# A change to a kernel

A Trainium2 kernel in raw Bass. Each change is traced through the code before it is run; then its result is given, and at the end why.

## The inputs

From the reference program:

~~~python
D_MODEL = 1024
BATCH = 1
SEQ = 512
DEPTH = 2
DEC_BATCH = 1
DEC_SEQ = 1024
PAST_LEN = 128
EPS = 1e-6
N_EVEN = (DEPTH + 1) // 2
N_ODD = DEPTH // 2
W_A = D_MODEL
S5_GROUP = 16
S5_GROUPS = W_A // S5_GROUP
S5_STATE = 64
MLA_HEADS = D_MODEL // 128
MLA_NOPE = 128
MLA_ROPE = 64
MLA_V = 128
W_B = MLA_HEADS * MLA_V
Q_LORA = (3 * D_MODEL) // 8
KV_LORA = D_MODEL // 4
ROPE_THETA = 10000.0
Q_BLOCK = 128
MLA_SCALE = (MLA_NOPE + MLA_ROPE) ** -0.5
W_C = D_MODEL
MLSTM_HEADS = 4
MLSTM_DH = W_C // MLSTM_HEADS
CONV_WIDTH = 3
CONV_PAD = CONV_WIDTH // 2
W_D = D_MODEL
GLA_HEADS = 4
GLA_DK_TOTAL = W_D // 2
GLA_DK = GLA_DK_TOTAL // GLA_HEADS
GLA_DV = W_D // GLA_HEADS
GATE_RANK = 16
GATE_TAU = 16.0
CHUNK = 64
EVEN_SPLITS = (W_A, W_A, Q_LORA, KV_LORA, MLA_ROPE, W_B)
IN_EVEN = sum(EVEN_SPLITS)
ODD_SPLITS = (W_C, W_C, W_C, W_C, 4 * MLSTM_HEADS, GLA_DK_TOTAL, GLA_DK_TOTAL, W_D, W_D, 2 * GATE_RANK)
IN_ODD = sum(ODD_SPLITS)
F32 = jnp.float32
~~~

The reference program's inputs, by name, type and shape:

~~~text
x_prompt: float32 [1, 512, 1024]
x_sample: float32 [1, 1024, 1024]
pre_norm: float32 [2, 1024]
post_norm: float32 [2, 1024]
e_w_in: float32 [1, 1024, 3776]
e_lam_re: float32 [1, 2, 64, 64]
e_lam_im: float32 [1, 2, 64, 64]
e_log_dt: float32 [1, 2, 64]
e_b_re: float32 [1, 2, 64, 64, 16]
e_b_im: float32 [1, 2, 64, 64, 16]
e_c_re: float32 [1, 2, 64, 16, 64]
e_c_im: float32 [1, 2, 64, 16, 64]
e_d_skip: float32 [1, 1024]
e_w_glu: float32 [1, 1024, 1024]
e_q_norm: float32 [1, 384]
e_w_uq: float32 [1, 384, 1536]
e_kv_norm: float32 [1, 256]
e_w_ukv: float32 [1, 256, 2048]
e_w_out: float32 [1, 2048, 1024]
o_w_in: float32 [1, 1024, 7216]
o_conv_w: float32 [1, 3, 1024]
o_conv_b: float32 [1, 1024]
o_w_q: float32 [1, 4, 256, 256]
o_w_k: float32 [1, 4, 256, 256]
o_gate_b: float32 [1, 16]
o_c_norm: float32 [1, 1024]
o_w_gate2: float32 [1, 2, 16, 512]
o_gate2_b: float32 [1, 2, 512]
o_d_norm: float32 [1, 1024]
o_w_out: float32 [1, 2048, 1024]
~~~

## The kernel

This version passes the check below. Parts that the changes do not touch are left out, as marked.

~~~python
from contextlib import ExitStack
import math
import numpy as np
import concourse.bass as bass
from concourse import mybir
F32 = mybir.dt.float32
F32R = mybir.dt.float32r
ALU = mybir.AluOpType
ACT = mybir.ActivationFunctionType
AX_X = mybir.AxisListType.X
AX_XY = mybir.AxisListType.XY
P = 128
D = 1024
KT = D // P
LP, LS = 512, 1024
T = LP + LS
NT = T // P
# ... lines 18 to 27 left out
CH = 8
NCS, NCP = LS // CH, LP // CH
IN_ODD = 7216
O_U, O_V, O_O, O_Z, O_G, O_Q, O_K, O_VD, O_ZD, O_LR = 0, 1024, 2048, 3072, 4096, 4112, 4624, 5136, 6160, 7184
MH, MD = 4, 256
GH, GK, GV = 4, 128, 256
def bc(ap, dim, n):
    a = ap.unsqueeze(dim)
    shape = list(a.shape)
    shape[dim] = n
    return a.broadcast_to(shape)
class Stage:
# ... lines 40 to 49 left out
    def runs(self):
        out = []
        for n in sorted(x.num for x in self.sems):
            if out and n == sum(out[-1]):
                out[-1][1] += 1
            else:
                out.append([n, 1])
# ... lines 57 to 62 stand in the diff
        self.sems.append(self.ctx.enter_context(self.nc.semaphore(f"{self.tag}_{name}")))
        return self.sems[-1]
    def block(self):
        return self.nc.Block()
# ... lines 67 to 75 left out
class GluStart:
# ... lines 77 to 79 left out
    def __init__(self, nc, d, outer):
        self.d = d
        self.w = d["e_w_glu"].rearrange("(k g c) n -> k c g n", g=8, c=GC)
        with Stage(nc, "gw") as s:
            s.sb("ahead", [P, 35 * D + 64])
# ... lines 85 to 106 left out
class AttentionStart:
    KC = 5
    def __init__(self, nc, outer):
        with Stage(nc, "aw") as s:
            s.sb("ahead", [P, 35 * D + 64])
# ... lines 112 to 120 left out
def even_front(nc, d, after):
# ... lines 122 to 124 left out
    NC = NCS + NCP
# ... lines 126 to 152 left out
    with Stage(nc, "ef") as s:
        hhi = s.sb("hhi", [P, KT, T], F32R)
        hlo = s.sb("hlo", [P, KT, T], F32R)
# ... lines 156 to 158 left out
        stage = [s.sb(f"stage{k}", [P, 512]) for k in range(4)]
        ident = s.sb("ident", [P, P])
# ... lines 161 to 176 left out
        area = s.sb("area", [P, 36 * NC + 1024 + 2304 + 1024])
        top = [0]
        def take(n):
            top[0] += n
            return area[:, top[0] - n:top[0]]
# ... lines 182 to 189 left out
        xt = [area[:, u * D:(u + 1) * D] for u in range(4)]
        hf = [area[:, (4 + u) * D:(5 + u) * D] for u in range(2)]
        sq = area[:, 6 * D:7 * D]
        pbase = 36 * NC + 1024
        small = area[:, pbase:pbase + 15 * Q].rearrange("p (k q) -> p k q", k=15)
        pt = [area[:, pbase + (15 + 4 * k) * Q:pbase + (19 + 4 * k) * Q].rearrange("p (k q) -> p k q", k=4) for k in range(4)]
        pw = [area[:, 9 * x * Q:9 * (x + 1) * Q].rearrange("p (k q) -> p k q", k=9) for x in range(2)]
        pc = [area[:, (18 + 8 * x) * Q:(26 + 8 * x) * Q].rearrange("p (k q) -> p k q", k=8) for x in range(2)]
        ring = [s.ps(f"ring{k}", [P, 512]) for k in range(3)]
# ... lines 199 to 203 left out
        after.bank = pb
        const_in, s5_in, warm_set, warm_done = (s.sem(x) for x in ("const_in", "s5_in", "warm_set", "warm_done"))
# ... lines 206 to 222 left out
        with s.block() as block:
            @block.sync
            def _(sp):
# ... lines 226 to 260 left out
                def lag_load(b):
# ... lines 262 to 264 left out
                    for t in range(CH):
                        at = (CH - 1 - t) * GC
                        sp.dma_start(wt[t * GC:(t + 1) * GC, :, :],
                                     d["lagrow"][4 * b:4 * b + 4, :, at:at + TC].rearrange("g c n -> c g n")).then_inc(wt_in, 16)
                w_load(0)
                x_load(0)
                sp.dma_start(ident[:, :], d["ident"][:, :]).then_inc(const_in, 16)
                sp.dma_start(gcol[:, :], d["pre_col"][0]).then_inc(const_in, 16)
# ... lines 273 to 314 left out
            def _(pool):
# ... lines 316 to 321 left out
                def decay(b):
                    if b:
                        pool.wait_ge(scan_done, 2 * b)
                    for dr, at in ((0, (1, NCP, NCP + 1, NC)), (1, (1, NCS, NCS + 1, NC))):
                        for lo, hi in (at[0:2], at[2:4]):
# ... lines 327 to 358 left out
            def _(act):
# ... lines 360 to 378 left out
                def store(x):
                    n = place[x]
                    src = stage[n % 4]
# ... lines 382 to 410 left out
                def evac(x):
# ... lines 412 to 414 left out
                    if x[0] == "y":
                        act.wait_ge(y_mm, x[1] + 1)
                        act.activation(stage[n % 4][:, 0:2 * NC], pb[x[1] % 2][:, 0:2 * NC], ACT.Gelu_apprx_tanh).then_inc(evac_done, 1)
                    else:
                        act.wait_ge(grp_done, x[1] + 1)
                        func = ACT.Silu if tiles[order[x[1]][0]][0] in ("za", "zb") else ACT.Copy
                        act.activation(stage[n % 4][:, :], ring[x[1] % 3][:, :], func).then_inc(evac_done, 1)
                    if n:
                        store(outs[n - 1])
                def lag_copy(b):
# ... lines 425 to 427 left out
                    for to, dr, at in ((slice(0, 8), 1, slice(0, TC)), (slice(8, 15), 0, slice(GC, TC))):
                        act.activation(rows[:, to, :].rearrange("p l c -> p (l c)"), pk[64 * dr:64 * dr + 64, at], ACT.Copy).then_inc(row_copy, 1)
# ... lines 430 to 432 left out
                act.wait_ge(const_in, 32)
# ... lines 434 to 502 left out
            def _(dve):
# ... lines 504 to 527 left out
                dve.wait_ge(const_in, 32)
# ... lines 529 to 540 left out
                link(tt(ident4[:, :], ident[0:4 * GC, 0:GC], ident[0:4 * GC, GC:2 * GC], ALU.add))
                for k in (2, 3):
                    link(tt(ident4[:, :], ident4[:, :], ident[0:4 * GC, k * GC:(k + 1) * GC], ALU.add))
# ... lines 544 to 564 left out
                def powers(tab, spans):
                    link(dve.memset(tab[0][:, 0:1, :], 1.0))
                    link(dve.memset(tab[1][:, 0:1, :], 0.0))
                    for n in spans:
                        for lo in range(0, n, 4):
                            m = min(4, n - lo, tab[0].shape[1] - 1 - n - lo)
# ... lines 571 to 645 left out
                def turns(b):
# ... lines 647 to 649 left out
                    for dr in range(2):
                        at = slice(NCP, NC) if dr == 0 else slice(0, NCS)
# ... lines 652 to 654 left out
                        out = [tn[:, x, dr, :, at] for x in range(2)]
# ... lines 656 to 752 left out
            def _(pe):
                def flip(i):
# ... lines 755 to 757 left out
                    for k in range(KT):
                        mm = pe.transpose(tp[i % 2][:, k * P:(k + 1) * P], xt[i % 4][:, k * P:(k + 1) * P], ident[:, :])
                    mm.then_inc(tp_done, 1)
                def group(n):
# ... lines 762 to 767 left out
                    out = ring[n % 3][:, :]
# ... lines 769 to 784 left out
                def lag(b):
# ... lines 786 to 790 left out
                    for x in range(2):
                        for dr in range(2):
                            for j in range(2):
                                at = 64 * dr + 32 * j
# ... lines 795 to 813 left out
                def chunk_out(b):
# ... lines 815 to 819 left out
                    for j in range(2):
# ... lines 821 to 823 left out
                        for x in range(2):
                            for dr in range(2):
                                at = GC * (1 - dr)
# ... lines 827 to 833 left out
                pe.wait_ge(const_in, 32)
# ... lines 835 to 873 left out
def glu(nc, d, start, after):
# ... lines 875 to 879 left out
    with Stage(nc, "gl") as s:
# ... lines 881 to 886 left out
        w1raw = s.sb("wraw1", [P, KT, W256])
# ... lines 888 to 890 left out
        s.sb("gap", [P, 424])
# ... lines 892 to 894 left out
        ring = [s.ps(f"ring{k}", [P, 512]) for k in range(4)]
# ... lines 896 to 915 left out
        with s.block() as block:
            @block.sync
            def _(sp):
# ... lines 919 to 943 left out
                for g in range(4, TG):
# ... lines 945 to 955 left out
                    if g == TG - 2:
# ... lines 957 to 961 left out
                        for x in range(2):
                            sp.dma_start(after.pos[:, x, :], d["rope_fm"][x][:, LP:T]).then_inc(after.pos_in, 16)
# ... lines 964 to 986 left out
            def _(act):
# ... lines 988 to 1009 left out
                def gate(g):
# ... lines 1011 to 1013 left out
                    act.activation(sg[g % 2][:, :], start.bank[g] if g < 2 else ring[g % 4][:, :], ACT.Sigmoid).then_inc(sg_done, 1)
# ... lines 1015 to 1081 left out
            def _(pe):
# ... lines 1083 to 1108 left out
                for g in range(NG, TG):
# ... lines 1110 to 1116 left out
                    for f in range(KT):
                        pe.matmul(ring[g % 4][:, :], whi[u][:, f, wc], ghi[c][:, f, :], start=(f == 0), stop=False)
                        pe.matmul(ring[g % 4][:, :], whi[u][:, f, wc], glo[c][:, f, :], start=False, stop=False)
                        mm = pe.matmul(ring[g % 4][:, :], wlo[u][:, f, wc], ghi[c][:, f, :], start=False,
                                       stop=(f == KT - 1))
                    mm.then_inc(grp_done, 1)
def attention(nc, d, ahead, start):
# ... lines 1124 to 1165 left out
    with Stage(nc, "at") as s:
        chi, clo = s.sb("chi", [P, KC, T], F32R), s.sb("clo", [P, KC, T], F32R)
# ... lines 1168 to 1170 left out
        assert ahead.bytes <= 4 * (2 * KC * T + 2 * KC * P + 3 * 4 * VD)
        ident = s.sb("ident", [P, P])
        st = [s.sb(f"st{u}", [P, 4]) for u in range(3)]
        idr = s.sb("idr", [P, P], F32R)
        qnh, qnl, qr, knh, knl, krh, krl = (s.sb(x, [P, T], F32R) for x in ("qnh", "qnl", "qr", "knh", "knl", "krh", "krl"))
# ... lines 1176 to 1178 left out
        s.sb("gap", [P, 32])
        cf, pos, pos_in = start.cf, start.pos, start.pos_in
        with Stage(nc, "ap") as o_:
            o_.sb("latents", [P, 2, KC, 512])
            kr2 = o_.sb("kr2", [P, 2, T])
# ... lines 1184 to 1188 left out
        with Stage(nc, "ay") as y_:
            y_.sb("skip", [P, T + 6 * 256])
            pr = [y_.sb(f"pr{u}", [P, LS]) for u in range(3)]
        qrr = s.sb("qrr", [P, T])
# ... lines 1193 to 1197 left out
        ring = [s.ps(f"ring{u}", [P, 512]) for u in range(3)]
        o = s.ps("o", [P, 512])
        r2 = [sc[1][:, 512:1024], o[:, :]]
        const_in, third_in, rope_set, over, warm_done = (s.sem(x) for x in ("const_in", "third_in", "rope_set", "over", "warm_done"))
# ... lines 1202 to 1238 left out
        with s.block() as block:
            @block.sync
            def _(sp):
# ... lines 1242 to 1247 left out
                def value_weights(p):
# ... lines 1249 to 1251 left out
                    for j in range(2):
                        at = (2 * (2 * p + j) + 1) * P
                        sp.dma_start(vraw[:, :, j, :], wkv[:, :, at:at + P]).then_inc(vw_in, 16)
                def rope_weights(p):
# ... lines 1256 to 1258 left out
                    for x in range(2):
                        for a in range(2):
                            at = 64 * x + 32 * a
                            sp.dma_start(rraw[p % 2][:, :, at:at + 32], wr[p, x, a]).then_inc(rw_in[p % 2], 16)
# ... lines 1263 to 1266 left out
                def query_rope(h):
# ... lines 1268 to 1270 left out
                    for x in range(2):
                        at = h // 2 * P + 64 * x + 32 * (h % 2)
                        for a in range(2):
                            sp.dma_start(qrr[64 * a + 32 * x:64 * a + 32 * x + 32, :], d["qr"][at:at + 32, :]).then_inc(qr_in, 16)
# ... lines 1275 to 1290 left out
                sp.dma_start(ident[:, :], d["ident"][:, :]).then_inc(const_in, 16)
# ... lines 1292 to 1309 left out
                for n in range(STEPS + 6):
# ... lines 1311 to 1321 left out
                    if n == STEPS - 6:
                        sp.wait_ge(pj_mm, len(made))
                        for i in range(2):
                            ahead.load(sp, i)
# ... lines 1326 to 1328 left out
            def _(pool):
# ... lines 1330 to 1359 left out
                def query_split(h, long):
                    t = slice(LP, T) if long else slice(0, LP)
# ... lines 1362 to 1397 left out
            def _(act):
# ... lines 1399 to 1421 left out
                def rope_swap(x):
# ... lines 1423 to 1426 left out
                    for a in range(2):
                        of, to = slice(64 * (1 - a), 64 * (2 - a)), slice(64 * a, 64 * (a + 1))
                        act.activation(r2[i % 2][to, :], ring[slot[x] % 3][of, :], ACT.Copy, scale=sign[of, :]).then_inc(swap_done, 1)
                def project_high(x):
                    act.wait_ge(pj_mm, made[x])
                    act.wait_ge(*reader(x))
                    act.activation(target(x, True), ring[slot[x] % 3][:, :], ACT.Copy).then_inc(ph_done, 1)
# ... lines 1434 to 1444 left out
                def turned_high(n, g):
# ... lines 1446 to 1449 left out
                    act.activation(pth[m % 2][:, 4 * g:4 * g + 4, n % 2, :],
                                   ring[slot["t", n, g] % 3][:, :].rearrange("p (c q) -> p c q", q=P), ACT.Copy).then_inc(hi_done, 1)
# ... lines 1452 to 1479 left out
                act.wait_ge(const_in, 16)
                act.activation(idr[:, :], ident[:, :], ACT.Copy).then_inc(id_set, 1)
                for n in range(STEPS + 2):
# ... lines 1483 to 1502 left out
                    if n == STEPS - 2:
                        ahead.high(act, 0)
            @block.vector
            def _(dve):
# ... lines 1507 to 1515 left out
                def query_rope(x):
# ... lines 1517 to 1524 left out
                    tt(by_position(r1[u][:, :], c), by_position(ring[slot[x] % 3][:, :], c), table(0, c), ALU.mult).then_inc(rope_mul, 1)
# ... lines 1526 to 1528 left out
                def project_low(x):
                    dve.wait_ge(ph_done, made[x])
                    dve.wait_ge(*reader(x))
                    tt(target(x, False), ring[slot[x] % 3][:, :], target(x, True).bitcast(F32), ALU.subtract).then_inc(pl_done, 1)
# ... lines 1533 to 1546 left out
                def turned_low(n, g):
                    m = n // 2
                    dve.wait_ge(hi_done, before(n) + g + 1)
                    tt(ptl[m % 2][:, 4 * g:4 * g + 4, n % 2, :], ring[slot["t", n, g] % 3][:, :].rearrange("p (c q) -> p c q", q=P),
# ... lines 1551 to 1582 left out
                for n in range(STEPS + 6):
# ... lines 1584 to 1599 left out
                    if n == STEPS - 2:
                        ahead.low(dve, 0)
            @block.tensor
            def _(pe):
# ... lines 1604 to 1620 left out
                def project(x):
                    kind, h, c = x
                    free(x)
                    out = ring[slot[x] % 3]
# ... lines 1625 to 1640 left out
                def rope_group(x):
# ... lines 1642 to 1645 left out
                    sums(ring[slot[x] % 3][:, :],
# ... lines 1647 to 1674 left out
                def turn(n, g):
# ... lines 1676 to 1680 left out
                    for c in range(4):
                        mm = pe.transpose(ring[slot["t", n, g] % 3][:, c * P:(c + 1) * P].bitcast(F32R), prr[n % 3][:, (4 * g + c) * P:(4 * g + c + 1) * P], identr[:, :])
# ... lines 1683 to 1704 left out
                pe.wait_ge(const_in, 16)
# ... lines 1706 to 1716 left out
class FirstPass:
    NT1 = 3
    KO = 2 * D // P
    def __init__(self, nc, outer, tag, w_out, yt, even):
# ... lines 1721 to 1725 left out
        with Stage(nc, tag) as s:
# ... lines 1727 to 1731 left out
            if not even:
                s.sb("gap", [P, 4 * D])
# ... lines 1734 to 1779 left out
class OddStart:
    NT0 = 4
    def __init__(self, outer):
        self.x_in = [outer.sem(f"x_in{u}") for u in range(4)]
        self.x1_done = [outer.sem(f"x1_done{u}") for u in range(2)]
        self.x1_total = [0, 0]
# ... lines 1786 to 1791 left out
class CellStart:
    G0 = 5
    CHUNK = (1, 2, 0)
    def __init__(self, nc, outer):
        with Stage(nc, "mw") as s:
# ... lines 1797 to 1802 left out
            self.a = s.sb("a", [P, 2, T])
            self.cs = s.sb("cs", [P, MH, 2, NT, 2])
            self.mask = s.sb("mask", [P, 2, P])
            s.sb("gap", [P, 64])
            self.ahi, self.alo = (s.sb(x, [P, 2, T], F32R) for x in ("ahi", "alo"))
        self.w_in, self.wt_mm, self.wth_done, self.wtl_done, self.m_mm, self.mh_done, self.ml_done = (
            outer.sem(x) for x in ("w_in", "wt_mm", "wth_done", "wtl_done", "m_mm", "mh_done", "ml_done"))
        self.ahi_done, self.alo_done, self.grp_done, self.mb_in, self.mask_in = (
            outer.sem(x) for x in ("ahi_done", "alo_done", "grp_done", "mb_in", "mask_in"))
# ... lines 1812 to 1825 left out
        _, wc, tc = self.part(g)
# ... lines 1827 to 1831 left out
def out_projection(nc, d, tag, pre, post, segments, even, odd=None):
    KO, NT1, order = pre.KO, pre.NT1, pre.order
    LAST = 4
    segs, first = [], 0
    for x, out, t0, n in segments:
        segs += [(x, out, first + i) for i in range(n)]
        first += n
# ... lines 1839 to 1845 stand in the diff
        s.sb("residual", [P, D])
        if even:
            whr, wlr = (s.sb(x, [P, KO - 1, D], F32R) for x in ("whi", "wlo"))
            pre.whi += [whr[:, k, :] for k in range(KO - 1)]
# ... lines 1850 to 1870 left out
        const_in = s.sem("const_in")
# ... lines 1872 to 1875 left out
        out_done = odd.x1_done if odd else [s.sem(f"out_done{u}") for u in range(2)]
        yt = d["yt"].rearrange("(k p) t -> p k t", p=P)
        if odd:
            hc_in, half_done, w1_in = s.sem("hc_in"), s.sem("half_done"), s.sem("w1_in")
            hhi, hlo = (x[:, 0:2, :, :].rearrange("p u (a k) t -> p (u a) k t", a=2) for x in (yhi, ylo))
            hraw = [raw[1][:, :].rearrange("p (k n) -> p k n", k=KT), w1raw[:, 2:4, 0, :].rearrange("p a (k n) -> p a k n", n=P)]
# ... lines 1882 to 1888 stand in the diff
            if even:
                return token_rows(x, 0, m)
            i = m if m < LP // P else m - LP // P
            return [(slice(0, P), x[i * P:(i + 1) * P, :])]
# ... lines 1893 to 1896 left out
        with s.block() as block:
            @block.sync
            def _(sp):
# ... lines 1900 to 1914 left out
                for i in range(pre.loaded, KO):
# ... lines 1916 to 1919 left out
                    if i == 5:
                        sp.dma_start(gain[:, :], post.partition_broadcast(P)).then_inc(const_in, 16)
# ... lines 1922 to 1934 left out
                for m in range(2, total):
                    if m > NT1:
                        tile(m)
                    if odd and m == total - 3:
                        sp.dma_start(hident[:, :], d["ident"][:, :]).then_inc(hc_in, 16)
# ... lines 1940 to 1946 left out
                if odd:
                    odd.x1_total = [loads(total - 2 + u) for u in range(2)]
# ... lines 1949 to 1954 left out
                    for k in (2, 3):
                        sp.wait_ge(odd.lo_done, 6 - k)
                        sp.dma_start(odd.raw23[k], d["o_w_in"][:, ODD_COLUMNS[k]:ODD_COLUMNS[k] + P].rearrange(
# ... lines 1958 to 2025 left out
            def _(dve):
# ... lines 2027 to 2047 left out
                dve.wait_ge(const_in, 16)
# ... lines 2049 to 2127 left out
def even_out_projection(nc, d, ahead, odd):
    out_projection(nc, d, "eo", ahead, d["post_norm"][0],
                   ((d["x_prompt"], d["x1"][0:LP, :], 0, LP // P), (d["x_sample"], d["x1"][LP:T, :], LP // P, LS // P)), True, odd)
def odd_front(nc, d, start, cell):
# ... lines 2132 to 2148 left out
    def turned(n):
        return 0 <= n < NG and tiles[order[n][0]][0] in ("vd", "vc")
    outs = []
    for n in range(NG):
        outs.append(("g", n))
        if turned(n - 1):
            outs.append(("t", n - 1))
    if turned(NG - 1):
# ... lines 2157 to 2160 left out
    for i, x in enumerate(outs):
        if not (x[0] == "g" and turned(x[1])):
# ... lines 2163 to 2184 left out
    with Stage(nc, "og") as s:
        s.sb("ahead", [P, 28 * D + 512])
        w23 = s.sb("w23", [P, 4, KT, P], F32R)
    with Stage(nc, "of") as s:
        lr = s.sb("lr", [96, T], F32R)
        am = [s.sb(f"am{u}", [P, 2, P]) for u in range(2)]
        s.sb("h0hi", [P, 4, KT, P], F32R)
        e = s.sb("e", [P, T])
        zg = [s.sb(f"zg{u}", [P, 2, P]) for u in range(2)]
# ... lines 2194 to 2208 stand in the diff
        state = [s.sb(f"state{u}", [P, GV]) for u in range(2)]
        h2lo = s.sb("h2lo", [P, KT, 4 * P], F32R)
        tv = [s.sb(f"tv{u}", [P, GV]) for u in range(2)]
        w2 = s.sb("w2", [96, 2, GK], F32R)
# ... lines 2213 to 2215 left out
        gcol, gain = (small[:, 72 + 8 * a:80 + 8 * a] for a in range(2))
        ss = [small[:, 88 + 4 * u:92 + 4 * u] for u in range(4)]
        b2 = [small[:, 104 + 2 * u:106 + 2 * u] for u in range(2)]
        st = [small[:, 108 + 4 * u:112 + 4 * u] for u in range(2)]
# ... lines 2220 to 2226 stand in the diff
        sf = [sb_[:, n, :] for n in (LP // P - 1, NT - 1)]
        def column_of(w_, k, f):
            return w_[:, f // 4, f % 4, :] if buf(k) == 1 else w_[:, f, :]
        def raw_of(k):
            if k in ahead:
                return ahead[k]
# ... lines 2233 to 2235 left out
        g_i, g_f, g_x, g_l, g_c, g_m, g_e, g_one = (t_[0:64, :] for t_ in (q, k_, q1, k1, x, e[:, :], vs[0], vs[1]))
        cu = [area[:, u * 2 * T:(u + 1) * 2 * T].rearrange("p (k t) -> p k t", k=2) for u in range(2)]
        ca = [t_[:, :, :].rearrange("p n c -> p (n c)").rearrange("p (k t) -> p k t", k=2) for t_ in (sb_, v)]
        xt = [area[:, u * D:(u + 1) * D] for u in range(4)]
        hf = [area[:, (4 + u) * D:(5 + u) * D] for u in range(2)]
        sq = area[:, 6 * D:7 * D]
        ring = [s.ps(f"ring{k}", [P, 512]) for k in range(3)]
        pk = s.ps("pk", [P, 1024])
        po = s.ps("po", [P, 1024])
        pa = s.ps("pa", [P, 512])
        cs = cell.cs
        cell.bank = [pk[:, 512:1024], po[:, 512:1024], pa[:, :], po[:, 0:512], pk[:, 0:512]]
# ... lines 2248 to 2254 stand in the diff
        t_mm, evac_done = s.sem("t_mm"), s.sem("evac_done")
        out_done = [s.sem(f"out_done{k}") for k in range(4)]
        lr_in, lr_hi, lr_done, own_done, w2_in, w2_hi, w2_done, qk_in, v_in = (
# ... lines 2258 to 2260 left out
        kt_mm, kt_done, kv_mm, tv_done, state_done, dec_done = (
            s.sem(n) for n in ("kt_mm", "kt_done", "kv_mm", "tv_done", "state_done", "dec_done"))
# ... lines 2263 to 2273 left out
        with s.block() as block:
            @block.sync
            def _(sp):
                def x_load(i):
                    if i == NT0:
                        for u in range(2):
                            sp.wait_ge(start.x1_done[u], start.x1_total[u])
# ... lines 2281 to 2288 left out
                def wait_tile(kind, i):
                    k = tiles.index((kind, i))
                    for c in range(3):
                        n = order.index((k, c))
                        slot_, value = landed[("t", n) if turned(n) else ("g", n)]
# ... lines 2294 to 2307 left out
                def head_load(h):
# ... lines 2309 to 2316 left out
                    sp.dma_start(k_, d["qkd"][(GH + h) * GK:(GH + h + 1) * GK, :]).then_inc(qk_in, 16)
                    for a in range(2):
                        wait_tile("vd", 2 * h + a)
                    sp.dma_start(v[:, :, :], d["tmo"][:, h * GV:(h + 1) * GV].rearrange("(n p) c -> p n c", p=P)).then_inc(v_in, 16)
                def z_load(h, n):
# ... lines 2322 to 2327 left out
                    sp.dma_start(zg[g % 2][:, :, :], d["kn"][h * GV:(h + 1) * GV, n * P:(n + 1) * P].rearrange("(a p) t -> p a t", p=P)).then_inc(z_in[g % 2], 16)
                def y_store(h, n):
                    g = h * NT + n
                    sp.wait_ge(yo_done, 2 * (g + 1))
                    sp.dma_start(d["yt"][D + h * GV:D + (h + 1) * GV, n * P:(n + 1) * P].rearrange("(a p) t -> p a t", p=P),
# ... lines 2333 to 2359 left out
                def cell_load():
# ... lines 2361 to 2369 left out
                    for x in range(2):
                        sp.dma_start(cell.mb[:, x, :], d["mrow"][MH * (1 - x), LP:T].partition_broadcast(P)).then_inc(cell.mb_in, 16)
                    for x, name in enumerate(("downto", "upto")):
                        sp.dma_start(cell.mask[:, x, :], d[name][:, :]).then_inc(cell.mask_in, 16)
                sp.dma_start(ident[:, :], d["ident"][:, :]).then_inc(const_in, 16)
                sp.dma_start(gcol[:, :], d["pre_col"][1]).then_inc(const_in, 16)
                for i in range(NT0, NT):
                    x_load(i)
                for dst, src in ((m_f, d["m_upto"]), (m_b, d["m_from"])):
                    sp.dma_start(dst[:, :], src[:, :]).then_inc(mask_in, 16)
                sp.dma_start(gain[:, :], d["o_d_norm"].rearrange("(k p) -> p k", p=P), allow_slow_non_contiguous=True).then_inc(mask_in, 16)
# ... lines 2381 to 2410 left out
                    sp.wait_ge(y_out[u], 16 * GH * NT // 2)
                    sp.wait_ge(a_out[u], 16 * MH // 2)
            @block.gpsimd
            def _(pool):
# ... lines 2415 to 2420 stand in the diff
                                       hhi[i // 4][:, :, i % 4 * P:(i % 4 + 1) * P].bitcast(F32), ALU.subtract).then_inc(lo_done, 1)
                done = 4
                for n in range(NG):
                    while done < NW and done <= order[n][0] + 1:
# ... lines 2425 to 2443 left out
            def _(act):
                def w_hi(k):
                    if k in ahead:
# ... lines 2447 to 2463 left out
                def store(i):
                    kind, n = outs[i]
                    k, c = order[n]
                    if kind == "g" and turned(n):
                        return
                    src = stage[i % 4]
# ... lines 2470 to 2478 left out
                def evac(x):
                    i = place[x]
                    if i >= 4:
                        if outs[i - 4][0] == "g" and turned(outs[i - 4][1]):
                            act.wait_ge(t_mm, sum(1 for y_ in outs[:i - 4] if y_[0] == "g" and turned(y_[1])) + 1)
# ... lines 2484 to 2492 left out
                    act.activation(stage[i % 4][:, :], ring[i % 3][:, :] if i else start.first, func, scale=GK ** -0.5 if name == "q" else 1.0).then_inc(evac_done, 1)
                    if i:
                        store(i - 1)
                def group_out(n):
# ... lines 2497 to 2500 left out
                    if turned(n - 1):
                        evac(("t", n - 1))
                def weights_out(h, i):
# ... lines 2504 to 2509 left out
                    act.activation(e[:, c * 512:(c + 1) * 512], kb[i % 2], ACT.Abs, bias=b2[h % 2][:, a:a + 1]).then_inc(abs_done, 1)
# ... lines 2511 to 2515 left out
                def decays(h, a):
# ... lines 2517 to 2533 left out
                    act.activation(e[:, :] if a else k1, e[:, :], ACT.Exp, scale=-1 / 16).then_inc(ex_done, 1)
                def key_out(h, m):
                    g = h * NS + m
                    act.wait_ge(kt_mm, g + 1)
                    if g >= 2:
                        act.wait_ge(kv_mm, g - 1)
                    act.activation(kt[g % 2][:, :], kb[g % 2][:, 0:P], ACT.Copy).then_inc(kt_done, 1)
                def value_out(h, m):
# ... lines 2542 to 2547 left out
                    act.activation(tv[g % 2][:, :], kb[g % 2][:, P:P + GV], ACT.Copy, scale=dc[:, a, 1, n:n + 1]).then_inc(tv_done, 1)
# ... lines 2549 to 2556 left out
                def sums(h, n):
# ... lines 2558 to 2562 left out
                    act.activation(y[u][:, :], ob[u][:, 0:GV], ACT.Square, accum_out=st[u][:, 0:1]).then_inc(osq_done, 1)
# ... lines 2564 to 2566 left out
                    act.activation(y[u][:, :], ob[u][:, 0:GV], ACT.Copy, scale=st[u][:, 3:4]).then_inc(y_done, 1)
# ... lines 2568 to 2579 left out
                def cell_high():
                    for x in range(2):
                        act.wait_ge(cell.wt_mm, x + 1)
                        act.activation(cell.wthi[:, x, :, :].rearrange("p m d -> p (m d)"), kb[x], ACT.Copy).then_inc(cell.wth_done, 1)
# ... lines 2584 to 2587 left out
                def cell_matrix():
                    act.wait_ge(cell.m_mm, 1)
                    act.activation(cell.mhi[:, :, :].rearrange("p k n -> p (k n)"), ob[0], ACT.Copy, scale=MD ** -0.5).then_inc(cell.mh_done, 1)
# ... lines 2591 to 2634 left out
                if turned(NG - 1):
# ... lines 2636 to 2640 left out
            def _(dve):
# ... lines 2642 to 2658 left out
                def negatives(h, i):
# ... lines 2660 to 2667 left out
                    dve.tensor_scalar(x[:, c * 512:(c + 1) * 512], kb[i % 2], b2[h % 2][:, a:a + 1], 0.0, ALU.add, ALU.min).then_inc(x_done, 1)
# ... lines 2669 to 2677 left out
                def weigh(h, a):
                    if a == 0:
                        dve.wait_ge(qk_in, 32 * (h + 1))
                    for i, (to, m, f) in enumerate(((q1, q1, q), (k1, k1, k_)) if a == 0 else ((q, q, x), (k_, k_, e[:, :]))):
# ... lines 2682 to 2708 left out
                def finish(h, n):
# ... lines 2710 to 2715 left out
                    for a in range(2):
                        dve.scalar_tensor_tensor(yo[u][:, a, :], ob[u][:, GV + a * P:GV + (a + 1) * P], gain[:, 2 * h + a:2 * h + a + 1],
                                                 zg[u][:, a, :], ALU.mult, ALU.mult).then_inc(yo_done, 1)
                def root_mean(h, n):
# ... lines 2720 to 2722 left out
                    dve.tensor_scalar(w_[:, 1:2], w_[:, 0:1], 1.0 / GV, EPS, ALU.mult, ALU.add).then_inc(oms_done, 1)
# ... lines 2724 to 2741 left out
                for i in range(NT0, NT + 1):
# ... lines 2743 to 2746 left out
                    if i == NT0 + 1:
                        dve.wait_ge(const_in, 32)
                    if i > NT0:
                        gains(i - 1)
                dve.wait_ge(mask_in, 48)
                dve.tensor_reduce(own[:, :], ident[0:96, :].rearrange("p (g a r) -> p a g r", a=2, r=16), AX_XY, ALU.add).then_inc(own_done, 1)
# ... lines 2753 to 2823 left out
                for m in range(2):
                    dve.wait_ge(cell.wth_done, m + 1)
                    tt(cell.wtlo[:, m, :, :].rearrange("p m d -> p (m d)"), kb[m],
# ... lines 2827 to 2832 left out
                dve.scalar_tensor_tensor(cell.mlo[:, :, :].rearrange("p k n -> p (k n)"), ob[0], MD ** -0.5,
                                         cell.mhi[:, :, :].rearrange("p k n -> p (k n)").bitcast(F32), ALU.mult, ALU.subtract).then_inc(cell.ml_done, 1)
            @block.tensor
            def _(pe):
                def flip(i):
# ... lines 2838 to 2840 left out
                    for k in range(KT):
                        mm = pe.transpose(tp[i % 2][:, k * P:(k + 1) * P], xt[i % 4][:, k * P:(k + 1) * P], ident[:, :])
                    mm.then_inc(tp_done, 1)
                def group(n, part=(0, KT)):
# ... lines 2845 to 2851 left out
                    out = ring[i % 3][:, :]
# ... lines 2853 to 2858 left out
                    if part[1] < KT:
                        return
                    mm.then_inc(grp_done, 1)
                    if turned(n - 1):
# ... lines 2863 to 2871 stand in the diff
                    pe.wait_ge(w2_done, 2 * (h + 1))
                    if h == 0:
                        pe.wait_ge(lr_done, 1)
                        pe.wait_ge(hf_done, 2 * NT)
# ... lines 2876 to 2879 left out
                    pe.matmul(kb[i % 2], w2[:, a, :], lr[:, c * 512:(c + 1) * 512], start=True, stop=True).then_inc(pre_mm, 1)
                def key_flip(h, m):
                    a, n, nx, first = steps[m]
                    g = h * NS + m
                    pe.wait_ge(qk_done, 4 * (h + 1))
                    if m < 2:
# ... lines 2886 to 2892 stand in the diff
                    pe.wait_ge(v_in, 16 * (h + 1))
                    pe.wait_ge(kt_done, g + 1)
                    pe.matmul(kb[g % 2][:, P:P + GV], kt[g % 2][:, :], v[:, n, :], start=True, stop=True).then_inc(kv_mm, 1)
                def scores(h, n):
# ... lines 2897 to 2900 left out
                    pe.matmul(pa[:, 0:P], k1[:, tc], q1[:, tc], start=True, stop=True)
                    pe.matmul(pa[:, P:2 * P], k_[:, tc], q[:, tc], start=True, stop=True).then_inc(a_mm, 1)
                def outputs(h, n):
# ... lines 2904 to 2916 left out
                    for j, (a, b) in enumerate(parts):
                        mm = pe.matmul(ob[u][:, 0:GV], a, b, start=(j == 0), stop=(j == len(parts) - 1))
                    mm.then_inc(o_mm, 1)
                def turn(h, n):
                    g = h * NT + n
# ... lines 2922 to 2928 stand in the diff
                        pe.wait_ge(gate_in, 2)
                        pe.wait_ge(tv_done, NS * GH)
                    else:
                        pe.wait_ge(gate_out, 3)
                        pe.wait_ge(yo_done, 2 * GH * NT)
                    for n in range(NT):
                        mm = pe.transpose((pk, po)[x_][:, n * 64:(n + 1) * 64], (g_c, g_e)[x_][:, n * P:(n + 1) * P], ident[0:64, 0:64])
                    mm.then_inc(gt_mm, 1)
                group(1)
                pe.wait_ge(const_in, 32)
# ... lines 2939 to 2954 left out
                def cell_flip():
                    pe.wait_ge(cell.w_in, 32)
                    pe.wait_ge(col_done, 2)
                    for x in range(2):
                        for m in range(2):
                            for k in range(2):
                                mm = pe.transpose(kb[x][:, m * MD + k * P:m * MD + (k + 1) * P],
                                                  cell.wraw[:, k, x * MD + m * P:x * MD + (m + 1) * P], ident[:, :])
                        mm.then_inc(cell.wt_mm, 1)
                def cell_product():
                    pe.wait_ge(cell.wtl_done, 2)
                    cell.matrix(pe, ob[0]).then_inc(cell.m_mm, 1)
# ... lines 2967 to 2995 left out
                if turned(NG - 1):
# ... lines 2997 to 3004 left out
def mlstm(nc, d, ahead, start):
    NC, CW_ = LS // W256, W256
# ... lines 3007 to 3046 left out
    with Stage(nc, "mh") as s:
        qh, ql = (s.sb(x, [P, 2, T], F32R) for x in ("qh", "ql"))
        s.sb("mb0", [P, 2, LS])
        at = s.sb("at", [P, 2, 6, MD])
# ... lines 3051 to 3053 left out
        s.sb("gap", [P, 3 * D - 32])
# ... lines 3055 to 3059 left out
        ident, sq = small[:, 0:P], small[:, P:P + MD]
# ... lines 3061 to 3063 left out
        ozl = s.sb("input", [P, 2, 2, T])
# ... lines 3065 to 3072 left out
        ring = [s.ps(f"ring{u}", [P, 512]) for u in range(4)]
# ... lines 3074 to 3082 left out
        y_out = ahead.y_out
# ... lines 3084 to 3092 left out
        def at_ring(*item):
            return ring[slot[item] % 4][:, :]
# ... lines 3095 to 3104 left out
        with s.block() as block:
            @block.sync
            def _(sp):
# ... lines 3108 to 3117 left out
                def mb_load(h, x):
# ... lines 3119 to 3125 left out
                    t = slice(LP, T) if x == 0 else slice(0, LP)
                    for y in range(2):
                        sp.dma_start(mb[x][:, y, :], d["mrow"][MH * (1 - y) + h, t].partition_broadcast(P)).then_inc(mb_in[x], 16)
                def v_load(h, x):
                    if h:
                        sp.wait_ge(o_mm, sample_over(h - 1) if x == 0 else 2 * NH * h)
                    t = slice(LP, T) if x == 0 else slice(0, LP)
# ... lines 3133 to 3136 left out
                def oz_last():
                    cols = slice((MH - 1) * MD, MH * MD)
                    for t in (slice(LP, T), slice(0, LP)):
# ... lines 3140 to 3154 left out
                sp.dma_start(ident[:, :], d["ident"][:, :]).then_inc(ident_in, 16)
# ... lines 3156 to 3161 left out
                for h in range(MH):
# ... lines 3163 to 3172 left out
                    else:
# ... lines 3174 to 3181 left out
                        for i in range(ahead.loaded):
                            ahead.load(sp, i)
# ... lines 3184 to 3190 left out
            def _(pool):
# ... lines 3192 to 3221 left out
                pool.wait_ge(start.mask_in, 32)
# ... lines 3223 to 3244 left out
            def _(act):
# ... lines 3246 to 3287 left out
                def keys(h, j):
# ... lines 3289 to 3292 left out
                    for dr in states_of(j):
                        for n in range(2):
                            i = 2 * (j - dr) + n
                            act.activation(at[:, dr, i, :], at_ring("x", h, j)[:, n * MD:(n + 1) * MD], ACT.Copy,
# ... lines 3297 to 3329 left out
                for h in range(MH):
# ... lines 3331 to 3376 left out
                    else:
                        act.wait_ge(ident_in, 16)
                        act.activation(small[:, 500:501], ident[:, 0:1], ACT.Sqrt)
                        for g in range(NH * h, NH * h + 8):
                            square(g)
                            if g == NH * h + 5:
                                ahead.high(act, 0)
                        root(h, 0)
                        for i in range(4):
# ... lines 3386 to 3392 left out
                            if i == 0:
                                ahead.high(act, 1)
# ... lines 3395 to 3399 left out
            def _(dve):
# ... lines 3401 to 3485 left out
                for h in range(MH):
# ... lines 3487 to 3501 left out
                    for b in range(NS_):
# ... lines 3503 to 3508 left out
                        if h + 1 == MH and b == 6:
                            ahead.low(dve, 0)
# ... lines 3511 to 3522 left out
                    else:
                        roots(h, 0)
                        outputs(NH * h + 8)
                        for i in range(3):
# ... lines 3527 to 3532 left out
                            if i == 0:
                                ahead.low(dve, 1)
# ... lines 3535 to 3544 left out
            def _(pe):
# ... lines 3546 to 3596 left out
                def turn_keys(h, j):
# ... lines 3598 to 3603 left out
                    for n in range(2):
                        for k in range(2):
                            t = LP + (2 * j + n) * P
                            mm = pe.transpose(at_ring("x", h, j)[:, n * MD + k * P:n * MD + (k + 1) * P], a[:, k, t:t + P], ident[:, :])
                    mm.then_inc(x_mm, 1)
                def update(h, i):
# ... lines 3610 to 3614 left out
                    for m in range(2):
                        free("d", h, i, m)
                        for n in range(2):
                            mm = pe.matmul(at_ring("d", h, i, m)[:, 0:MD + 2], at[:, dr, 2 * (j - dr) + n, m * P:(m + 1) * P], v[0][:, 2 * j + n, :],
                                           start=(n == 0), stop=(n == 1))
                        mm.then_inc(d_mm, 1)
                def turn_weights(h):
                    pe.wait_ge(w_in, 32 * (h + 1))
                    for x in range(2):
                        free("w", h, x)
                        for m in range(2):
                            for k in range(2):
                                mm = pe.transpose(at_ring("w", h, x)[:, m * MD + k * P:m * MD + (k + 1) * P],
                                                  wraw[:, k, x * MD + m * P:x * MD + (m + 1) * P], ident[:, :])
# ... lines 3629 to 3711 left out
def even_layer(nc, d):
# ... lines 3713 to 3718 left out
    ahead = FirstPass(nc, sems["ex"], "ew", d["e_w_out"], d["yt"], True)
# ... lines 3720 to 3727 left out
    ahead = FirstPass(nc, sems["oy"], "ow", d["o_w_out"], d["yt"], False)
    mlstm(nc, d, ahead, cell_start)
    sems["mx"].over()
    d["linked"] = sems["oy"], ahead
def odd_layer(nc, d):
    last, ahead = d["linked"]
# ... lines 3734 to 3804 left out
    for name, shape in INPUTS.items():
# ... lines 3806 to 3814 left out
    for name, shape in SCRATCH.items():
# ... lines 3816 to 3821 left out
~~~

## The check

Each version is built for the chip and then run in the instruction-level simulator with its race detector on. The run must end, and the outputs must be finite and agree with the reference within bounds. A version can fail by a data race, a semaphore race, a deadlock, NaN or inf, wrong values, a read of memory that it has not written, or a refusal by the build. The simulator fills memory that was never written with NaN and refuses most reads of bytes that still belong to an earlier tile.

## Change 1, to the kernel above

~~~diff
--- before.py
+++ after.py
@@ -57,6 +57,10 @@
         return out
     def sb(self, name, shape, dt=F32):
         return self.ctx.enter_context(self.nc.sbuf_tensor(f"{self.tag}_{name}", shape, dt))
+    def words(self, name, shape):
+        with self.nc.sbuf_tensor(f"{self.tag}_{name}", shape, F32) as plain:
+            pass
+        return plain, self.sb(f"{name}_w", shape, F32R)
     def ps(self, name, shape):
         return self.ctx.enter_context(self.nc.psum_tensor(f"{self.tag}_{name}", shape, F32))
     def sem(self, name):
@@ -1839,7 +1843,7 @@
     total = first
     with Stage(nc, tag + "w") as s:
         s.sb("ahead", [P, pre.bytes // 4])
-        w1raw = s.sb("w1raw", [P, 4, 2, 512])
+        w1raw, w1words = s.words("w1raw", [P, 4, 2, 512])
     with Stage(nc, tag) as s:
         s.sb("ahead", [P, pre.bytes // 4 - 3 * D])
         w0 = [s.sb(f"w0{x}", [P, KT, P], F32R) for x in ("hi", "lo")]
@@ -1882,7 +1886,7 @@
             hwhi, hwlo = ([w0[u][:, :, :], whr[:, 2 * u:2 * u + 2, 0:512].rearrange("p a (k n) -> p a k n", n=P)] for u in range(2))
             odd.first = acc[0][:, 0:512]
             odd.h0, odd.w01 = (hhi, hlo), (hwhi, hwlo)
-            odd.stage = [w1raw[:, k, 1, :] for k in range(4)]
+            odd.stage, odd.stagew = ([w[:, k, 1, :] for k in range(4)] for w in (w1raw, w1words))
             odd.raw23 = {k: hx[3 - k][:, :].rearrange("p (k n) -> p k n", k=KT) for k in (2, 3)}
             flip_at = {(10, 0, 12): 0, (10, 1, 8): 1, (11, 0, 8): 2, (11, 1, 0): 3}
         def tokens(x, m):
@@ -2194,15 +2198,16 @@
         s.sb("h0lo", [P, 4, KT, P], F32R)
         wraw = s.sb("wraw", [P, KT, P])
         ident, m_f, m_b = (s.sb(n, [P, P]) for n in ("ident", "m_f", "m_b"))
-        y = [s.sb(f"y{u}", [P, GV]) for u in range(2)]
+        y, yw = zip(*(s.words(f"y{u}", [P, GV]) for u in range(2)))
         small = s.sb("small", [P, 128])
         s.sb("w0", [P, 2, KT, P], F32R)
         yo = [s.sb(f"yo{u}", [P, 2, P]) for u in range(2)]
         kt = [s.sb(f"kt{u}", [P, P]) for u in range(2)]
         cw = s.sb("cw", [P, 8, 4])
-        s.sb("gap", [P, 32 + 192])
+        s.sb("gap", [P, 32 + 64])
+        identw = s.sb("identw", [P, P], F32R)
         s.sb("wst", [P, 4, 2, 512])
-        area = s.sb("area", [P, 5 * T])
+        area, areaw = s.words("area", [P, 5 * T])
         v = s.sb("v", [P, NT, GV])
         sb_ = s.sb("sb", [P, NT, GV])
         h1hi, h1lo, h2hi = (s.sb(n, [P, KT, 4 * P], F32R) for n in ("h1hi", "h1lo", "h2hi"))
@@ -2220,7 +2225,7 @@
         own = small[0:96, 116:118]
         hhi, hlo = (start.h0[0], h1hi, h2hi), (start.h0[1], h1lo, h2lo)
         (w0hi, w1hi), (w0lo, w1lo) = start.w01
-        stage, ahead = start.stage, start.raw23
+        stage, stagew, ahead = start.stage, start.stagew, start.raw23
         w2hi, w2lo, w3hi, w3lo = (w23[:, a, :, :] for a in range(4))
         whi, wlo = (w0hi, w1hi, w2hi, w3hi), (w0lo, w1lo, w2lo, w3lo)
         q, k_, q1, k1, x = (area[:, i * T:(i + 1) * T] for i in range(5))
@@ -2248,7 +2253,7 @@
         tp = [pk, po]
         kb = [pk[:, 0:512], pk[:, 512:1024]]
         ob = [po[:, 0:512], po[:, 512:1024]]
-        const_in, mask_in = s.sem("const_in"), s.sem("mask_in")
+        const_in, mask_in, words_set = s.sem("const_in"), s.sem("mask_in"), s.sem("words_set")
         x_in, sq_done, ms_done, rt_done, rs_done = start.x_in, start.sq_done, start.ms_done, start.rt_done, start.rs_done
         xn_done, tp_done, hf_done, hi_done, lo_done = start.xn_done, start.tp_done, start.hf_done, start.hi_done, start.lo_done
         w_in, whi_done, wlo_done, grp_done = start.w_in, start.whi_done, start.wlo_done, start.grp_done
@@ -2415,6 +2420,8 @@
                 def w_lo(k):
                     pool.wait_ge(whi_done, k + 1)
                     pool.tensor_tensor(wlo[buf(k)], raw_of(k), whi[buf(k)].bitcast(F32), ALU.subtract).then_inc(wlo_done, 1)
+                pool.wait_ge(const_in, 32)
+                pool.tensor_copy(identw[:, :], ident[:, :]).then_inc(words_set, 1)
                 for i in range(NT0, NT):
                     pool.wait_ge(hi_done, i + 1)
                     pool.tensor_tensor(hlo[i // 4][:, :, i % 4 * P:(i % 4 + 1) * P], hf[i % 2].rearrange("p (k t) -> p k t", k=KT),
@@ -2863,9 +2870,11 @@
                         turn_group(n - 1)
                 def turn_group(n):
                     i, j = place[("t", n)], place[("g", n)]
+                    if not any(turned(x) for x in range(n)):
+                        pe.wait_ge(words_set, 1)
                     pe.wait_ge(evac_done, max(j + 1, i - 2))
                     for b in range(4):
-                        mm = pe.transpose(ring[i % 3][:, b * P:(b + 1) * P], stage[j % 4][:, b * P:(b + 1) * P], ident[:, :])
+                        mm = pe.transpose(ring[i % 3][:, b * P:(b + 1) * P].bitcast(F32R), stagew[j % 4][:, b * P:(b + 1) * P], identw[:, :])
                     mm.then_inc(t_mm, 1)
                 def gates(h, i):
                     a, c = divmod(i, 3)
@@ -2886,7 +2895,8 @@
                         pe.wait_ge(x_done, 6 * (h + 1))
                     if g >= 2:
                         pe.wait_ge(tv_done, g - 1)
-                    pe.transpose(kb[g % 2][:, 0:P], (k_ if a else k1)[:, n * P:(n + 1) * P], ident[:, :]).then_inc(kt_mm, 1)
+                    at = (T if a else 3 * T) + n * P
+                    pe.transpose(kb[g % 2][:, 0:P].bitcast(F32R), areaw[:, at:at + P], identw[:, :]).then_inc(kt_mm, 1)
                 def key_value(h, m):
                     a, n, nx, first = steps[m]
                     g = h * NS + m
@@ -2922,7 +2932,7 @@
                     u = g % 2
                     pe.wait_ge(y_done, g + 1)
                     for a in range(2):
-                        mm = pe.transpose(ob[u][:, GV + a * P:GV + (a + 1) * P], y[u][:, a * P:(a + 1) * P], ident[:, :])
+                        mm = pe.transpose(ob[u][:, GV + a * P:GV + (a + 1) * P].bitcast(F32R), yw[u][:, a * P:(a + 1) * P], identw[:, :])
                     mm.then_inc(y_mm, 1)
                 def gate_flip(x_):
                     if x_ == 0:
~~~

### Trace

1. The diff in order.
 - `Stage.words`: allocates a plain F32 tensor, frees it, then allocates an F32R tensor named `{name}_w`.
 - `out_projection`: `w1raw` gains `w1words`; `odd.stagew` views the same four halves.
 - `odd_front` buffers: `y`/`yw`; gap 224 to 96 words; new `identw` [P,128] F32R; `area`/`areaw`.
 - Unpacking of `stagew`; new semaphore `words_set`.
 - Pool: wait `const_in` 32, copy `ident` to `identw`, increment `words_set`.
 - PE `turn_group`: one wait on `words_set`, F32R transposes into `ring`.
 - PE `key_flip`: F32R transpose from `areaw` into `kb`.
 - PE `turn`: F32R transpose from `yw` into `ob`.

2. Do both names of `words` cover the same bytes? The plain tensor is released by its `with`, and the next allocation has the same shape and element size, so it takes the same place. `AttentionStart` and the `ap`/`ay` stages already use tensors whose stage has closed. Names differ by `_w`, so `y0_w`, `y1_w`, `area_w`, `w1raw_w` do not collide. Within the stage, only the second allocation holds space, so nothing after it moves. `zip` yields tuples, and `y[u]`, `yw[u]` index them normally.

3. Do later addresses move? Gap before: 32+192 = 224 words. After: 96+128 = 224 words. `wst` stays put. The layout around it can be checked: in `eo`, `w0hi`, `w0lo` (1024 words each) and `residual` (1024) end at `pre.bytes // 4`, where `w1raw` begins. In `of`, `w0` is 2048 words, then `yo` 512, `kt` 256, `cw` 32, gap 224, which is 1024 after `w0`. So `wst` lies on `w1raw`, and `identw` covers words 896 to 1023 of the former `residual`.

4. Who else uses those 128 words? Two owners are candidates: the earlier `residual`, and a later cell buffer. In `mw`, `a` is 3072 words, `cs` is 4*2*12*2 = 192, `mask` 256, gap 64, a sum of 512 after `a`. If `a` ends at `wst`, it spans `w0`, `yo`, `kt`, `cw` and the gap exactly; its start is in omitted lines. On that placement `a` also covers `yo`, which is written until the last `finish`. A fill of `a` over `yo` has to follow the last `turn`, because `yo` comes from the transposed `ob`. `identw` is last read by that same `turn`. A load split by columns could have another guard, but those lines are omitted, as is its wait.

5. Is the pool write to `identw` ordered after the preceding stage's accesses to `residual`? Engine work inside the previous block precedes it. The outgoing `x1` DMAs can still be in flight, since `sp` waits on `start.x1_done` only inside `x_load(NT0)`, after issuing the `ident` load. The pool copy waits only for `const_in`. This would race if `residual` were the source of one of the last two stores. The source of those stores is in omitted lines; the printed name and its single allocation, against two `out_done` semaphores, fit an input tile better than an output. It stays a risk, not a finding.

6. Semaphores. `const_in` receives 16 from `ident` and 16 from `gcol`, total 32, so the full value proves both have landed. The Trainium skill's DMA page says only the full increment shows landing; 32 is the full total here. `words_set` has one increment from the pool copy and one wait value, 1. Pool reaches the copy before its `hi_done` loop, and the `ident` DMA precedes the `x1_done` wait, so no printed cycle runs through it.

7. Does every F32R transpose follow the wait? `turn_group(n)` is called for turned n only. At the first one, no earlier x is turned, so `any` is false and the wait runs. If n = 0 were turned, `range(0)` is empty and the wait also runs. Later ones skip it; PE has already stopped on the value. `tiles` contains `vd` (`wait_tile("vd", ...)` searches it), so some group is turned. `key_flip` follows `gates`, which waits on later products, and `turn` comes after that. The single wait covers them all.

8. Indices of `areaw`. The order is `(q, k_, q1, k1, x)` at multiples of T = 1536. For a = 1, `at` = 1536 + n*128, which is `k_`; for a = 0, 4608 + n*128, which is `k1`. At n = 11: 1536+1408 = 2944 to 3072, the end of `k_`; 4608+1408 = 6016 to 6144, the end of `k1`. Both agree with the old slices.

9. Are written bytes present under the alias? `stage[j % 4]` is written by ACT before `evac_done`, awaited as `max(j + 1, i - 2)`. `stagew` slices `[:, k, 1, :]` in the same way. `k_` and `k1` are covered by `qk_done` 4*(h+1) with the additional `x_done` wait for the early trips; `y[u]` by `y_done` g+1. No wait was removed. WAR paths through `t_mm`, `kt_mm`, `y_mm` keep their increments on the transposes themselves.

10. Operand legality. Output, data and identity are all F32R, and the PSUM slices are bitcast as in attention's `turn`, which transposes `prr` with `identr` into `ring...bitcast(F32R)`. Sizes are 128 by 128. Could values be shortened? Attention splits the turned result into high and low from the same PSUM words, a scheme whose low part matters only if the transpose carries full words. The Trainium skill's PSUM page says an fp32 transpose writes the input dtype uncast. It does not separately describe F32R, so exactness is not proved by it. The identity holds 0 and 1, unaffected by a rounding pool write. A pool output in F32R already occurs in `w_lo`.

11. PSUM neighbours. `kb[g%2][:, 0:P]` and the later matmul at P onward share a bank in PE order; each transpose result is copied out by `key_out` before `key_value`, which waits `kt_done` g+1. The same holds for `ob`: the `y` transposes land at columns 256 to 511 after `y_done`, when the sums have been consumed. Bank use is unchanged.

12. Weighing: aliases, indices, waits and operands close. The riskiest new access is the early pool write to `identw` over the old `residual` tail; the printed lines give it `pool.wait_ge(const_in, 32)` and the end of the preceding block, and leave open only a DMA still reading there. No certain fault appears, so the forecast is a pass, with a data race as the leading alternative.

Verdict before the run: it passes the check (chance of passing: 73 in 100).

### Result

The version failed with a data race.

~~~text
RaceCondition: Single-core race (core 0)
WRITE(of_identw) without proper synchronization with prior op READ(ew_xt0) that updates ox_x1_done0 to 128, but this WRITE only waited on ox_x1_done0 >= 112 since its last clear or decrement (32 increments before that are not counted). The prior op is SDMA packets on HWDGE queue of Activation (qActDynamicHW) engines 0,1,2,3,4,5,6,7,8,9,10,11,12,13,14,15 (#160 on engine 0).
Prior Instruction I-16343 : ACT DMACopy wait:S[eo_out_ready]>=11 out=[dt.float32@s_x1_set+530432:[[8192, 128], [1, 1024]]] in=[dt.float32@ew_xt0_set:[[1024, 128], [1, 1024]]] queue=qActDynamicHW mode=Copy oob_is_err=True cce_op=AluOpType.bypass single_packet=False ant_dge_precooked=True  update:S[ox_x1_done0]+=16
Current Instruction I-18381 :  PL TensorCopy wait:S[of_const_in]>=32 out=[dt.float32r@of_identw_set:[[128, 128], [1, 128]]] in=[dt.float32@of_ident_set:[[128, 128], [1, 128]]]  update:S[of_words_set]++1
~~~

## Trying a fix

Step 5 found this gap: the pool write of `of_identw` waits only for `const_in` 32, while the ACT-queue store still reads `ew_xt0`, not `residual`. The write is covered to `ox_x1_done0` 112; the store brings it to 128. Pool needs `x_load`'s `x1_total` waits directly, before the copy.

~~~diff
--- before.py
+++ after.py
@@ -2422,4 +2422,6 @@
                     pool.tensor_tensor(wlo[buf(k)], raw_of(k), whi[buf(k)].bitcast(F32), ALU.subtract).then_inc(wlo_done, 1)
                 pool.wait_ge(const_in, 32)
+                for u in range(2):
+                    pool.wait_ge(start.x1_done[u], start.x1_total[u])
                 pool.tensor_copy(identw[:, :], ident[:, :]).then_inc(words_set, 1)
                 for i in range(NT0, NT):
~~~

The same totals already guard `x_load(NT0)`, so they likely cover the final stores. Those stores were issued by the previous stage and need nothing from Pool, so no cycle forms, and `words_set` keeps its single increment. The remaining risk is a hidden fault: a later load of cell buffer `a` over `identw` whose omitted wait does not cover the last `turn`, or an F32R operand that the checker refuses. These weigh less than the closed race. Chance of passing: 80 in 100.

The patched version passed the check.

The pass confirms that Pool lacked the wait; the patched version was not run on a chip. It cures the fault and keeps the whole change. It gives up overlap of the `identw` copy with the last stores. The message asks for `u` = 0; no run tested whether `u` = 1 is needed. Copying after Pool's first `hi_done` wait would likely also serve. That earlier-stage stores "need nothing from Pool" rests on left-out lines.

## Why change 1 failed

The rule, from the Trainium skill's DMA page, is that the full completion count orders later work after a DMA; the completion of another DMA on another queue, issued before any wait for the first, does not. Before the change, those 128 words lay in the stage's `gap` reservation, and this copy did not exist. On a chip, a late store could send identity values into columns 896 to 1023 of `x1`. That is real, timing-dependent harm, not run on hardware.

The trace in hindsight. Step 5 asked the right question and put it aside: "fit an input tile better than an output. It stays a risk, not a finding." The direction of the tile was guessed from its name and its single allocation. The printed line is `s.sb("residual", [P, D])` with its result discarded, as with `"ahead"` and `"gap"`. That fits a reservation for someone else's tile, and the message names `ew_xt0` as the tile being read. Together with `s.sb("ahead", [P, pre.bytes // 4 - 3 * D])`, it points to the last D words of the area `pre` holds; the lines that place `ew_xt0` are left out.

The step had also noted that `sp` waits for `start.x1_done` only after issuing the `ident` load, so stores were meant to outlive the block. Step 12 repeated that the printed lines "leave open only a DMA still reading there" and still forecast a pass. The sums in steps 3 and 4 recount correctly. Step 4 names a second worry, the cell buffer over `identw`; whether the two overlap rests on left-out lines, and the patched version passed.

To carry over. When a new buffer is carved from a gap and written early in a stage, find which earlier tile held those bytes, treating an allocation whose result is discarded as a possible reservation for a live one. Then check that the write is ordered, by a direct wait or through a chain of waits, after the full count of every earlier DMA that reads or writes those bytes, including one handed over from the previous stage.
